# Reordering of the feed-forward operand sums, differences and low-half splits on VectorE in the last down-projection loop

A Trainium2 kernel in raw Bass, reviewed for correctness before it was run.

## The reference

~~~python
import math
import jax, jax.numpy as jnp
from jax import lax
import numpy as np
D_MODEL = 1024
BATCH = 1
SEQ = 512
DEPTH = 1
HEAD_DIM = 64
D_MIX = D_MODEL
D_MOBA = D_MIX // 2
D_RET = D_MIX - D_MOBA
N_HEADS_MOBA = D_MOBA // HEAD_DIM
N_HEADS_RET = D_RET // HEAD_DIM
N_PROJ = 3 * D_MOBA + 4 * D_RET
MOBA_BLOCK = 256
MOBA_TOPK = 3
Q_BLOCK = 128
RET_CHUNK = 256
REL_BUCKETS = 32
REL_MAX_DIST = 128
ROPE_BASE = 10000.0
D_FF = ((8 * D_MODEL // 3 + 255) // 256) * 256
CONV_WIDTH = 3
EPS = 1e-6
NEG = -1e30
kernel_name = 'hybrid_moba_retention_block'
def rmsnorm(x, g):
    xf = x.astype(jnp.float32)
    y = xf * lax.rsqrt(jnp.mean(xf * xf, axis=-1, keepdims=True) + EPS)
    return (y * g.astype(jnp.float32)).astype(x.dtype)
def t5_bucket(rel):
    n = jnp.maximum(rel, 0)
    max_exact = REL_BUCKETS // 2
    n_f = jnp.maximum(n, 1).astype(jnp.float32)
    large = max_exact + (jnp.log(n_f / max_exact) / math.log(REL_MAX_DIST / max_exact)
                         * (REL_BUCKETS - max_exact)).astype(jnp.int32)
    large = jnp.minimum(large, REL_BUCKETS - 1)
    return jnp.where(n < max_exact, n, large)
def moba_attention(q, k, v, rel_bias):
    B, H, S, D = q.shape
    nb = S // MOBA_BLOCK
    n_sel = min(MOBA_TOPK, nb)
    scale = D ** -0.5
    kb = k.reshape(B, H, nb, MOBA_BLOCK, D)
    vb = v.reshape(B, H, nb, MOBA_BLOCK, D)
    k_mean = jnp.mean(kb.astype(jnp.float32), axis=3).astype(k.dtype)
    bias_t = rel_bias.T.astype(jnp.float32)
    head_ix = jnp.arange(H)[None, :, None, None, None]
    blk_pos = jnp.arange(MOBA_BLOCK, dtype=jnp.int32)
    gather = jax.vmap(jax.vmap(lambda blocks, ix: blocks[ix]))
    def one_query_block(i):
        q0 = i * Q_BLOCK
        qi = lax.dynamic_slice_in_dim(q, q0, Q_BLOCK, axis=2)
        t = q0 + jnp.arange(Q_BLOCK, dtype=jnp.int32)
        c = q0 // MOBA_BLOCK
        gate = jnp.einsum('bhqd,bhnd->bhqn', qi, k_mean).astype(jnp.float32)
        gate = jnp.where(jnp.arange(nb) < c, gate, -jnp.inf)
        _, idx = lax.top_k(gate, n_sel)
        valid = idx < c
        k_sel = gather(kb, idx)
        v_sel = gather(vb, idx)
        s_sel = jnp.einsum('bhqd,bhqnkd->bhqnk', qi, k_sel).astype(jnp.float32) * scale
        pos_sel = idx[..., None] * MOBA_BLOCK + blk_pos
        bias_sel = bias_t[head_ix, t5_bucket(t[:, None, None] - pos_sel)]
        s_sel = jnp.where(valid[..., None], s_sel + bias_sel, NEG)
        k_own = lax.dynamic_slice_in_dim(k, c * MOBA_BLOCK, MOBA_BLOCK, axis=2)
        v_own = lax.dynamic_slice_in_dim(v, c * MOBA_BLOCK, MOBA_BLOCK, axis=2)
        rel_own = t[:, None] - (c * MOBA_BLOCK + blk_pos)[None, :]
        s_own = jnp.einsum('bhqd,bhkd->bhqk', qi, k_own).astype(jnp.float32) * scale
        bias_own = bias_t[:, t5_bucket(rel_own)]
        s_own = jnp.where(rel_own >= 0, s_own + bias_own, NEG)
        logits = jnp.concatenate(
            [s_sel.reshape(B, H, Q_BLOCK, n_sel * MOBA_BLOCK), s_own], axis=-1)
        p = jax.nn.softmax(logits, axis=-1).astype(v.dtype)
        p_sel = p[..., :n_sel * MOBA_BLOCK].reshape(B, H, Q_BLOCK, n_sel, MOBA_BLOCK)
        p_own = p[..., n_sel * MOBA_BLOCK:]
        return (jnp.einsum('bhqnk,bhqnkd->bhqd', p_sel, v_sel)
                + jnp.einsum('bhqk,bhkd->bhqd', p_own, v_own))
    outs = lax.map(one_query_block, jnp.arange(S // Q_BLOCK, dtype=jnp.int32))
    return outs.transpose(1, 2, 0, 3, 4).reshape(B, H, S, D)
def rotary(x):
    S, D = x.shape[2], x.shape[3]
    inv = ROPE_BASE ** (-jnp.arange(0, D, 2, dtype=jnp.float32) / D)
    ang = jnp.arange(S, dtype=jnp.float32)[:, None] * inv[None, :]
    cos, sin = jnp.cos(ang), jnp.sin(ang)
    x1, x2 = x[..., :D // 2], x[..., D // 2:]
    return jnp.concatenate([x1 * cos - x2 * sin, x1 * sin + x2 * cos], axis=-1)
def retention(q, k, v, g):
    B, H, S, D = q.shape
    C = RET_CHUNK
    NC = S // C
    qf = rotary(q.astype(jnp.float32))
    kf = rotary(k.astype(jnp.float32)) * (D ** -0.5)
    vf = v.astype(jnp.float32)
    log_gamma = jnp.log(1.0 - 2.0 ** (-5.0 - jnp.arange(H, dtype=jnp.float32)))
    n = jnp.arange(C, dtype=jnp.float32)
    rel = n[:, None] - n[None, :]
    decay_mask = jnp.where(rel >= 0, jnp.exp(jnp.maximum(rel, 0.0)[None] * log_gamma[:, None, None]), 0.0)
    qc = qf.reshape(B, H, NC, C, D)
    kc = kf.reshape(B, H, NC, C, D)
    vc = vf.reshape(B, H, NC, C, D)
    scores = jnp.einsum('bhcnd,bhcmd->bhcnm', qc, kc) * decay_mask[None, :, None]
    y_inner = jnp.einsum('bhcnm,bhcme->bhcne', scores, vc)
    decay_end = jnp.exp((C - 1.0 - n)[None, :] * log_gamma[:, None])
    kv = jnp.einsum('bhcmd,bhcme->bhcde', kc * decay_end[None, :, None, :, None], vc)
    chunk_decay = jnp.exp(C * log_gamma)[None, :, None, None]
    def step(state, kv_c):
        return state * chunk_decay + kv_c, state
    _, r_prev = lax.scan(step, jnp.zeros((B, H, D, D), jnp.float32), jnp.moveaxis(kv, 2, 0))
    r_prev = jnp.moveaxis(r_prev, 0, 2)
    decay_start = jnp.exp((n + 1.0)[None, :] * log_gamma[:, None])
    y_cross = jnp.einsum('bhcnd,bhcde->bhcne', qc, r_prev) * decay_start[None, :, None, :, None]
    y = (y_inner + y_cross).reshape(B, H, S, D)
    mu = jnp.mean(y, axis=-1, keepdims=True)
    var = jnp.mean(jnp.square(y - mu), axis=-1, keepdims=True)
    y = (y - mu) * lax.rsqrt(var + EPS)
    y = y.transpose(0, 2, 1, 3).reshape(B, S, H * D)
    return (jax.nn.silu(g.astype(jnp.float32)) * y).astype(q.dtype)
def setup_inputs(seed: int = 0) -> dict:
    key = jax.random.key(seed)
    ks = jax.random.split(key, 12)
    L = DEPTH
    def nrm(k, shape, scale):
        return jax.random.normal(k, shape, jnp.float32) * scale
    return {
        'x': nrm(ks[0], (BATCH, SEQ, D_MODEL), 1.0),
        'norm_mix_pre': 1.0 + nrm(ks[1], (L, D_MODEL), 0.05),
        'w_in': nrm(ks[2], (L, D_MODEL, N_PROJ), D_MODEL ** -0.5),
        'rel_bias': nrm(ks[3], (REL_BUCKETS, N_HEADS_MOBA), 0.5),
        'w_out': nrm(ks[4], (L, D_MIX, D_MODEL), D_MIX ** -0.5),
        'norm_mix_post': 1.0 + nrm(ks[5], (L, D_MODEL), 0.05),
        'norm_ffn_pre': 1.0 + nrm(ks[6], (L, D_MODEL), 0.05),
        'w_up': nrm(ks[7], (L, D_MODEL, 2 * D_FF), D_MODEL ** -0.5),
        'conv_w': nrm(ks[8], (L, CONV_WIDTH, 2 * D_FF), CONV_WIDTH ** -0.5),
        'conv_b': nrm(ks[9], (L, 2 * D_FF), 0.02),
        'w_down': nrm(ks[10], (L, D_FF, D_MODEL), D_FF ** -0.5),
        'norm_ffn_post': 1.0 + nrm(ks[11], (L, D_MODEL), 0.05),
    }
def reference(x, norm_mix_pre, w_in, rel_bias, w_out, norm_mix_post,
              norm_ffn_pre, w_up, conv_w, conv_b, w_down, norm_ffn_post):
    B, S, _ = x.shape
    S_pad = -(-S // MOBA_BLOCK) * MOBA_BLOCK
    def heads(t, n_heads):
        return t.reshape(B, S_pad, n_heads, HEAD_DIM).transpose(0, 2, 1, 3)
    for l in range(DEPTH):
        h = rmsnorm(x, norm_mix_pre[l])
        proj = jnp.einsum('bsd,dn->bsn', h, w_in[l])
        proj = jnp.pad(proj, ((0, 0), (0, S_pad - S), (0, 0)))
        qa, ka, va, qr, kr, vr, gr = jnp.split(
            proj, np.cumsum([D_MOBA, D_MOBA, D_MOBA, D_RET, D_RET, D_RET])[:].tolist(), axis=-1)
        ya = moba_attention(heads(qa, N_HEADS_MOBA), heads(ka, N_HEADS_MOBA),
                            heads(va, N_HEADS_MOBA), rel_bias)
        ya = ya.transpose(0, 2, 1, 3).reshape(B, S_pad, D_MOBA)
        yr = retention(heads(qr, N_HEADS_RET), heads(kr, N_HEADS_RET),
                       heads(vr, N_HEADS_RET), gr)
        y = jnp.concatenate([ya, yr], axis=-1)[:, :S]
        y = jnp.einsum('bsn,nd->bsd', y, w_out[l])
        x = x + rmsnorm(y, norm_mix_post[l])
        h = rmsnorm(x, norm_ffn_pre[l])
        u = jnp.einsum('bsd,df->bsf', h, w_up[l])
        up = jnp.pad(u, ((0, 0), (CONV_WIDTH - 1, 0), (0, 0)))
        u = conv_b[l] + sum(conv_w[l, j] * up[:, j:j + S] for j in range(CONV_WIDTH))
        a, b = jnp.split(u, 2, axis=-1)
        f = jax.nn.gelu(a, approximate=True) * b
        y = jnp.einsum('bsf,fd->bsd', f, w_down[l])
        x = x + rmsnorm(y, norm_ffn_post[l])
    return x
_drawn_inputs = setup_inputs
def setup_inputs(seed=0):
    import zlib
    import numpy as np
    out = dict(_drawn_inputs(seed))
    spreads = {}
    factors = {'conv_b': 3.396}
    for name, (base, spread) in spreads.items():
        noise = np.random.default_rng([zlib.crc32(name.encode()), seed]).standard_normal(out[name].shape)
        drawn = base * np.exp(spread * noise) if base else spread * noise
        out[name] = __import__('jax').numpy.asarray(drawn.astype(out[name].dtype))
    for name, factor in factors.items():
        out[name] = (out[name] * factor).astype(out[name].dtype)
    return out
~~~

## The kernel before

This version passed the check below.

Parts that the change does not touch are left out, as marked.

~~~python
import math
from contextlib import ExitStack
import concourse.bass as bass
import numpy as np
from concourse import mybir
F32 = mybir.dt.float32
F32R = mybir.dt.float32r
ALU = mybir.AluOpType
ACT = mybir.ActivationFunctionType
AX = mybir.AxisListType
P = 128
SEQ, D = 512, 1024
HD = 64
HEADS = 8
DMIX = HEADS * HD
PAIRS = HEADS // 2
DFF = 2816
FT = DFF // P
KT = D // P
ST = SEQ // P
EPS = 1e-6
BUCKETS, MAX_DIST = 32, 128
VEC = SEQ + P
GROUPS = [1, 0, 2, 4, 3, 5, 6]
KA, QA, VA, KR, QR, VR, GR = range(7)
NU = 7
OUT0 = NU * PAIRS
UP0 = OUT0 + 2 * KT
SWEEP = FT // 2
SLOTS = 4
PLAIN = 2
UP_WHEN = {1: 0, 2: 4, 7: 5, 4: 9, 6: 10, 5: 13, 3: 15}
# ... lines 33 to 36 left out
UP_UNITS = [("plain", 0, j) for j in range(4)] + [u for _, u in sorted(_steady, key=lambda e: e[0]) if u not in _tail] + _tail
UP_AT = {u: n for n, u in enumerate(UP_UNITS)}
EARLY_DOWN = 4
PLAIN_DONE = UP_AT["plain", PLAIN - 1, 3] + 1
UP_LOADS = {1: (0, 0), 4: (1, 1), 2: (0, 1)}
UP_ADDS = {7: (1, 0), 6: (1, 1), 3: (0, 1), 5: (1, 0)}
UP_NEXT = {1: 7, 7: 6, 6: 3, 4: 5}
DOWN0 = UP0 + len(UP_UNITS) - EARLY_DOWN
COUPLES = 6
DOWN_UNITS = [(1, 0), (1, 1), (1, 2), (5, 0), (1, 3), (5, 1), (6, 0), (1, 4), (5, 2), (1, 5), (5, 3),
# ... lines 47 to 49 left out
TAIL_UNITS = 3
DOWN_AT = {u: n for n, u in enumerate(DOWN_UNITS)}
CHAINS = {"x": ((1, (0, 0)), (5, (0, 1)), (6, (1, 1)), (4, (1, 0))),
          "y": ((3, (1, 1)), (7, (0, 1))),
          "z": ((2, (1, 0)),)}
STAGE = {p: (c, k) for c, stages in CHAINS.items() for k, (p, _) in enumerate(stages)}
BLOCK = {p: b for stages in CHAINS.values() for p, b in stages}
CHAIN_ORDER = [(STAGE[p][0], g) for p, g in DOWN_UNITS if STAGE[p][1] == 0]
RAWS = 6
F_EARLY = {(2, 5): (0,), (2, 7): (1,), (2, 8): (2,), (2, 9): (3,), (2, 10): (4,), (5, 9): (5,), ("down", 0): (6,),
           (5, 10): (7,), (3, 10): (8,)}
F_DIFF = {(2, 4): 0, (2, 6): 1, (5, 7): 2, (5, 8): 3}
F_SLOTS = 17
def shares_at(n):
    def upto(k):
        return min(9 if k < 9 else max(k, 10) + min(max(k - 11, 0) // 3, 6), len(DOWN_UNITS))
    return range(upto(n - 1), upto(n))
def pairs_of(g):
    return 2 if g < COUPLES - 1 else 1
def raw_of(n):
    p, g = DOWN_UNITS[n]
# ... lines 71 to 75 left out
def down_n(k):
    return UP0 + UP_AT["down", k] if k < EARLY_DOWN else DOWN0 + k
def unit_of(n):
    if n < UP0:
# ... lines 80 to 105 left out
POOL_TO = 1
# ... lines 107 to 117 left out
def build(nc, x, norm_mix_pre, w_in, rel_bias, w_out, norm_mix_post, norm_ffn_pre, w_up,
          conv_w, conv_b, w_down, norm_ffn_post, rotary, decay, onehot, out):
    ctx = ExitStack()
    with ctx:
        def sb(name, shape, dt=F32):
            return ctx.enter_context(nc.sbuf_tensor(name, shape, dt))
        def sem(name):
            return ctx.enter_context(nc.semaphore(name))
# ... lines 126 to 149 left out
        with ExitStack() as below:
            below.enter_context(nc.sbuf_tensor("rows_below", [P, (FT - 4) * SEQ], F32))
            fy = below.enter_context(nc.sbuf_tensor("fy", [P, 2, SEQ], F32R))
        work = sb("work", [P, 11776])
        with ExitStack() as mixer:
            qsA, ksA, qsR, ksR = [mixer.enter_context(nc.sbuf_tensor(name, [P, 2, SEQ], F32R))
# ... lines 156 to 182 left out
        T_OF = {7: 0, 4: 1, 6: 2, 5: 3}
# ... lines 184 to 229 left out
        banks = ctx.enter_context(nc.psum_tensor("bank", [P, 8, 512], F32))
        bank = [banks[:, b, :] for b in range(8)]
        UNIT_BANK = [0, 1, 0, 1, 0, 1, 7]
        S_BANK, T_BANK, YA_BANK, YR_BANK = (2, 3), (4, 5), 6, 7
        O_BANK = [(0, 1), (5, 6), (2, 3), (4, 7)]
        H_BANK = [(2, 3), (4, 5), (6, 7), (2, 3)] + O_BANK
        UP_BANK = [(0, 1, 5, 6), (2, 3, 4, 7)]
        X_BANK, Y_BANK = [(0, 1), (2, 3), (4, 5)], [6, 7]
# ... lines 238 to 245 left out
        DOWN_BANK = {1: (0, 1), 5: (2, 3), 6: (6, 7), 4: (4, 5), 3: (2, 3), 7: (6, 7), 2: (0, 1)}
# ... lines 247 to 317 left out
        bias_dram = nc.dram_tensor("bias_vectors", (HEADS, VEC), F32, kind="Internal")
# ... lines 319 to 327 left out
        def _(sp):
# ... lines 329 to 384 left out
            for n, (p, g) in enumerate(DOWN_UNITS):
# ... lines 386 to 389 left out
                sp.dma_start(raw_unit(n), w_block(p, g)).then_inc(raw_loaded[c], 16)
                if (p, g) == (1, COUPLES - 1):
                    sp.wait_ge(vtap0, FT)
                    sp.dma_start(gains[:, 1, :], norm_ffn_post[0].partition_broadcast(P)).then_inc(gains3_loaded, 16)
# ... lines 394 to 499 left out
        def _(pe):
# ... lines 501 to 526 left out
            FRONT, BACK = slice(0, SEQ // 2), slice(SEQ // 2, SEQ)
# ... lines 528 to 799 left out
            def down_rows(n, r):
                p, g = DOWN_UNITS[n]
                c = slot_of(down_n(n))
                for kk in range(pairs_of(g)):
                    rows, cols = slice(r * P, r * P + P), slice(kk * 512, kk * 512 + 512)
                    for m in range(3):
                        ins = three(bank[DOWN_BANK[p][r]][:], f_unit(n, 0)[:, kk, rows], f_unit(n, 1)[:, kk, rows],
                                    ws[:, c, 0, cols], ws[:, c, 1, cols], m,
                                    p != 2 and g == 0 and kk == 0 and m == 0,
                                    g == COUPLES - 1 and kk == pairs_of(g) - 1 and m == 2, p == 2)
                return ins
            def down_unit(n):
# ... lines 812 to 814 left out
                for r in range(2):
                    ins = down_rows(n, r)
                    if r == 0 and g == COUPLES - 1:
                        ins.then_inc(first_half, 1)
                ins.then_inc(unit_done, 1)
# ... lines 820 to 835 left out
            for n, (p, g) in enumerate(DOWN_UNITS[:-TAIL_UNITS]):
                if n < EARLY_DOWN:
                    continue
                if g == 0 and p == 6:
# ... lines 840 to 859 left out
        def _(act):
# ... lines 861 to 1160 left out
            def first_copy():
                act.wait_ge(f_ready, FT)
                for r in range(2):
                    act.wait_ge(first_half, 1) if r == 0 else act.wait_ge(unit_done, DOWN0 + DOWN_AT[1, COUPLES - 1] + 1)
                    nc.scalar.activation(first_sum[:, r, :], bank[DOWN_BANK[1][r]][:], ACT.Copy).then_inc(first_copied, 1)
            def fifth_copy():
                act.wait_ge(c11_done, SWEEP - PLAIN)
                act.wait_ge(unit_done, DOWN0 + DOWN_AT[5, COUPLES - 1] + 1)
                for r in range(2):
                    nc.scalar.activation(g_sum[:, r, :], bank[DOWN_BANK[5][r]][:], ACT.Copy).then_inc(fifth_copied, 1)
            SQUARES = ((0, 1), (1, 1), (2, 0), (2, 1), (3, 0), (3, 1), (0, 0), (1, 0))
# ... lines 1172 to 1189 left out
            AHEAD = 4
            for n in range(len(UP_UNITS)):
                if unit_of(UP0 + n + AHEAD)[0] == "down":
                    down_hi(unit_of(UP0 + n + AHEAD)[1])
                else:
                    up_split_hi(n + AHEAD)
                up_post(n)
                if n < 4:
                    blocks_hi(n)
                for m in F_EARLY.get(UP_UNITS[n], ()):
                    f_hi_of(m)
            last = {p: DOWN_AT[p, COUPLES - 1] for p in range(1, 8)}
            for n in range(AHEAD + EARLY_DOWN, len(DOWN_UNITS)):
                down_hi(n)
                if n == AHEAD + EARLY_DOWN:
                    gate_gelu(SWEEP - 1, 0)
                    gate_gelu(SWEEP - 1, 1)
                for m in shares_at(n):
                    f_hi_of(m)
                if n == last[1] + 4:
# ... lines 1210 to 1224 left out
        def _(dve):
# ... lines 1226 to 1447 left out
            h_low(ST + 2)
            h_low(ST + 3)
            def tap(t, j):
                a = 2 * FT * j + t
                return conv[:, a:a + 1]
            def gate_taps(i, r, src):
                c = ca[:, r, :]
                dve.wait_ge(gtap2, 2 * i + r + 1)
                nc.vector.scalar_tensor_tensor(c[:, 1:SEQ], src[:, 0:SEQ - 1], tap(2 * i + r, 1), c[:, 1:SEQ],
                                               ALU.mult, ALU.add).then_inc(gtap1, 1)
                dve.wait_ge(gtap1, 2 * i + r + 1)
                nc.vector.scalar_tensor_tensor(c[:, 2:SEQ], src[:, 0:SEQ - 2], tap(2 * i + r, 0), c[:, 2:SEQ],
                                               ALU.mult, ALU.add).then_inc(gtap0, 1)
            def value_taps(i, r, src):
                c = cb[:, r, :]
                dve.wait_ge(vtap2, 2 * i + r + 1)
                nc.vector.scalar_tensor_tensor(c[:, 1:SEQ], src[:, 0:SEQ - 1], tap(FT + 2 * i + r, 1), c[:, 1:SEQ],
                                               ALU.mult, ALU.add).then_inc(vtap1, 1)
                dve.wait_ge(vtap1, 2 * i + r + 1)
                nc.vector.scalar_tensor_tensor(c[:, 2:SEQ], src[:, 0:SEQ - 2], tap(FT + 2 * i + r, 0), c[:, 2:SEQ],
                                               ALU.mult, ALU.add).then_inc(vtap0, 1)
            def f_tile(i, r):
                dve.wait_ge(gelu_done, 2 * i + r + 1)
                dve.wait_ge(vtap0, 2 * i + r + 1)
                nc.vector.tensor_tensor(fT[:, 2 * i + r, :], ca[:, r, :], cb[:, r, :], ALU.mult).then_inc(f_ready, 1)
            def f_tiles(i):
                dve.wait_ge(gelu_done, 2 * i + 2)
                dve.wait_ge(vtap0, 2 * i + 2)
                nc.vector.tensor_tensor(fT[:, 2 * i:2 * i + 2, :], ca[:], cb, ALU.mult).then_inc(f_ready, 2)
            def up_split_lo(n):
                c = slot_of(UP0 + n)
                dve.wait_ge(w_hi, UP0 + n + 1)
                nc.vector.tensor_tensor(ws[:, c, 1, :], up_raw(UP0 + n), f32(ws[:, c, 0, :]), ALU.subtract).then_inc(w_lo, 1)
            def c11(i):
                dve.wait_ge(p1_kept, i - PLAIN + 1)
                here = both(x_pair(i), 0, 256)
                nc.vector.tensor_tensor(here, here, s1[(i - PLAIN) % 3], ALU.add).then_inc(c11_done, 1)
            def up_sum(n):
                p, i = UP_UNITS[n][:2]
                if p not in (6, 5, 3):
                    return
                done = i - PLAIN
                dve.wait_ge(unit_done, UP0 + n + 1)
                sums = both(x_pair(i), 256, 512)
                if p == 6:
                    dve.wait_ge(p4_kept, done + 1)
                    if done:
                        dve.wait_ge(vtap0, 2 * i)
                    nc.vector.tensor_tensor(vneg[:, :, 0:256], sums, kept4, ALU.add).then_inc(v_left, 1)
                if p == 5:
                    dve.wait_ge(p7_kept, done + 1)
                    nc.vector.tensor_tensor(vneg[:, :, 256:512], sums, kept7[done % 2], ALU.add).then_inc(v_right, 1)
                if p == 3:
                    c11(i)
            def up_post(n):
                p, i = UP_UNITS[n][:2]
                if p == "plain":
                    j = UP_UNITS[n][2]
                    src = bank[UP_BANK[i][j]][:]
                    if j % 2 == 0:
                        gate_taps(i, j // 2, src)
                    else:
                        value_taps(i, j // 2, src)
                        f_tile(i, j // 2)
                    return
                end = i == SWEEP - 1
                if p == 1 and i - 2 >= PLAIN:
                    value_row(i - 2, 0)
                if p == 4 and end:
                    value_row(i - 1, 0)
                if p == 3 and not end:
                    value_row(i, 1)
                if p == "down" and i >= 2:
                    value_row(SWEEP - 1, i - 2)
                if p == 4 and i > PLAIN and not end:
                    gate_row(i - 1, 0)
                if p == 6 and i > PLAIN:
                    gate_row(i - 1, 0 if end else 1)
                if (p, i) == ("down", 0):
                    gate_row(SWEEP - 2, 1)
                if p == 7 and i - 2 >= PLAIN:
                    f_tiles(i - 2)
                if (p, i) == ("down", 1):
                    f_tiles(SWEEP - 2)
            def value_row(i, r):
                value_taps(i, r, vneg[:, r, :])
            def gate_row(i, r):
                gate_taps(i, r, bank[x_pair(i)[r]][:])
            def block_sums(r):
                here = slice(r * P, (r + 1) * P)
                first, second = [bank[b][:].rearrange("p (k c) -> p k c", k=4) for b in H_BANK[ST + 2 + r]]
                t3, t4, t2n, t1n = [t[:, :, here] for t in tF]
                dve.wait_ge(h_kept, 2 * r + 2)
                dve.wait_ge(h_hi, 2 * (ST + 2 + r) + 2)
                nc.vector.tensor_tensor(t1n, hF[:, 0:4, here], first, ALU.subtract).then_inc(t_sum, 1)
                dve.wait_ge(t_sum, 4 * r + 1)
                nc.vector.scalar_tensor_tensor(t2n, second, -1.0, t1n, ALU.mult, ALU.subtract).then_inc(t_sum, 1)
                dve.wait_ge(t_sum, 4 * r + 2)
                nc.vector.scalar_tensor_tensor(t3, t2n, -1.0, hF[:, 0:4, here], ALU.mult, ALU.subtract).then_inc(t_sum, 1)
                nc.vector.scalar_tensor_tensor(t4, t2n, -1.0, hF[:, 4:8, here], ALU.mult, ALU.subtract).then_inc(t_sum, 1)
            def blocks_lo(m):
                p = (7, 4, 6, 5)[m]
                dve.wait_ge(t_hi, m + 1)
                nc.vector.tensor_tensor(t_block(p, 1), tF[m], f32(t_block(p, 0)), ALU.subtract).then_inc(t_lo, 1)
            def f_lo_of(n):
                f_share_lo(n)
                f_sum_of(n)
            def f_share_lo(n):
                g = DOWN_UNITS[n][1]
                dve.wait_ge(f_hi, n + 1)
                nc.vector.tensor_tensor(two(f_unit(n, 1), g), f_operand(n), f32(two(f_unit(n, 0), g)),
                                        ALU.subtract).then_inc(f_lo, 1)
            def f_sum_of(n):
                p, g = DOWN_UNITS[n]
                a11, a12, a21, a22 = f_block(g, 0, 0), f_block(g, 1, 0), f_block(g, 0, 1), f_block(g, 1, 1)
                if p == 5:
                    dve.wait_ge(f_lo, n + 1)
                    nc.vector.tensor_tensor(a11, a21, a11, ALU.add).then_inc(f_sum2, 1)
                if p == 6:
                    dve.wait_ge(f_lo, n + 1)
                    nc.vector.tensor_tensor(a21, a11, a12, ALU.subtract).then_inc(f_sum4, 1)
                if p == 4:
                    dve.wait_ge(f_lo, n + 1)
                    nc.vector.tensor_tensor(a22, a11, a22, ALU.subtract).then_inc(f_sum3, 1)
            def f_difference(g):
                dve.wait_ge(f_ready, min(4 * g + 4, FT))
                nc.vector.tensor_tensor(f_block(g, 0, 1), f_block(g, 1, 1), f_block(g, 0, 1), ALU.subtract).then_inc(f_diff, 1)
            def down_lo(n):
                c, w = slot_of(down_n(n)), 512 * pairs_of(DOWN_UNITS[n][1])
                dve.wait_ge(w_hi, down_n(n) + 1)
                nc.vector.tensor_tensor(ws[:, c, 1, 0:w], raw_unit(n), f32(ws[:, c, 0, 0:w]), ALU.subtract).then_inc(w_lo, 1)
            def rows_wait(p, r):
                if r == 0:
                    dve.wait_ge(first_half, 1 + sorted(range(1, 8), key=lambda q: DOWN_AT[q, COUPLES - 1]).index(p))
                else:
                    dve.wait_ge(unit_done, DOWN0 + DOWN_AT[p, COUPLES - 1] + 1)
            def e_sums():
                for r in range(2):
                    rows_wait(6, r)
                    dve.wait_ge(first_copied, r + 1)
                    nc.vector.tensor_tensor(e_sum[:, r, :], first_sum[:, r, :], bank[DOWN_BANK[6][r]][:],
                                            ALU.subtract).then_inc(e_done, 1)
            def g_sums():
                for r in range(2):
                    dve.wait_ge(fifth_copied, r + 1)
                    dve.wait_ge(e_done, r + 1)
                    nc.vector.tensor_tensor(g_sum[:, r, :], e_sum[:, r, :], g_sum[:, r, :], ALU.add).then_inc(g_done, 1)
            def e4_sums():
                for r in range(2):
                    rows_wait(4, r)
                    dve.wait_ge(g_done, r + 1)
                    nc.vector.tensor_tensor(e_sum[:, r, :], e_sum[:, r, :], bank[DOWN_BANK[4][r]][:],
                                            ALU.add).then_inc(e4_done, 1)
            def add_block(s, half, p, src):
                r = s % 2
                rows_wait(p, r)
                nc.vector.tensor_tensor(block_sum(s, half), src[:, r, :], bank[DOWN_BANK[p][r]][:],
                                        ALU.add).then_inc(block_done, 1)
            SQUARES = ((0, 1), (1, 1), (2, 0), (2, 1), (3, 0), (3, 1), (0, 0), (1, 0))
            def gain(s, half):
                dve.wait_ge(block_sq, SQUARES.index((s, half)) + 1)
                src = bank[DOWN_BANK[2][s]][:] if s < 2 and not half else block_sum(s, half)
                nc.vector.scalar_tensor_tensor(finished(s, half), src, -1.0 if half else 1.0,
                                               gains[:, 1, half * 512:half * 512 + 512],
                                               ALU.mult, ALU.mult).then_inc(down_gained, 1)
            def residual(s, half, gained):
                dve.wait_ge(d_rstd, (2, 3, 0, 1).index(s) + 1)
                dve.wait_ge(down_gained, gained)
                nc.vector.scalar_tensor_tensor(finished(s, half), finished(s, half), rstd[:, 12 + s:13 + s],
                                               xs[:, s, half * 512:half * 512 + 512],
                                               ALU.mult, ALU.add).then_inc(down_added, 1)
            for r in range(2):
                block_sums(r)
            AHEAD = 4
            for n in range(len(UP_UNITS)):
                up_sum(n)
                if unit_of(UP0 + n + AHEAD)[0] == "down":
                    down_lo(unit_of(UP0 + n + AHEAD)[1])
                else:
                    up_split_lo(n + AHEAD)
                up_post(n)
                if n < 4:
                    blocks_lo(n)
                if UP_UNITS[n] in F_DIFF:
                    f_difference(F_DIFF[UP_UNITS[n]])
                for m in F_EARLY.get(UP_UNITS[n], ()):
                    if n + 1 < len(UP_UNITS):
                        f_lo_of(m)
            last = {p: DOWN_AT[p, COUPLES - 1] for p in range(1, 8)}
            late_share, = F_EARLY[UP_UNITS[-1]]
            gate_row(SWEEP - 1, 0)
            gate_row(SWEEP - 1, 1)
            f_share_lo(late_share)
            for n in range(AHEAD + EARLY_DOWN, len(DOWN_UNITS)):
                if n == last[6] + 4:
                    e_sums()
                    g_sums()
                if n == AHEAD + EARLY_DOWN + 1:
                    f_tiles(SWEEP - 1)
                down_lo(n)
                if n == AHEAD + EARLY_DOWN + 2:
                    f_sum_of(late_share)
                    f_difference(COUPLES - 2)
                if n == AHEAD + EARLY_DOWN + 4:
                    f_difference(COUPLES - 1)
                for m in shares_at(n):
                    f_lo_of(m)
                if n == last[4] + 3:
                    e4_sums()
                    dve.wait_ge(gains3_loaded, 16)
                if n == last[3] + 4:
                    for r in range(2):
                        dve.wait_ge(g_done, r + 1)
                        add_block(r, 1, 3, g_sum)
                if n == last[3] + 5:
                    gain(0, 1)
                    gain(1, 1)
                if n == last[7] + 3:
                    for r in range(2):
                        dve.wait_ge(e4_done, r + 1)
                        add_block(2 + r, 0, 7, e_sum)
                        add_block(2 + r, 1, 7, g_sum)
                if n == last[7] + 4:
                    gain(2, 0)
                    gain(2, 1)
                if n == last[7] + 5:
                    gain(3, 0)
                    gain(3, 1)
            for r in range(2):
                residual(2 + r, 0, 2 * r + 3)
                residual(2 + r, 1, 2 * r + 4)
            gain(0, 0)
            residual(0, 1, 7)
            residual(0, 0, 7)
            gain(1, 0)
            residual(1, 1, 8)
            residual(1, 0, 8)
def rotary_table():
    inv = np.float32(10000.0) ** (-np.arange(0, HD, 2, dtype=np.float32) / np.float32(HD))
    ang = (np.arange(SEQ, dtype=np.float32)[None, :] * inv.astype(np.float32)[:, None]).astype(np.float64)
    cos = np.tile(np.cos(ang), (4, 1))
    sin = np.concatenate([-np.sin(ang), np.sin(ang)] * 2, axis=0)
    return np.stack([cos, sin], axis=1).astype(np.float32)
def decay_vectors():
    gamma = 1.0 - 2.0 ** (-5.0 - np.arange(HEADS, dtype=np.float64))
    dist = np.arange(VEC) - (P - 1)
    return np.where(dist >= 0, gamma[:, None] ** np.maximum(dist, 0), 0.0).astype(np.float32) * np.float32(HD ** -0.5)
def bucket_onehot():
    dist = np.arange(VEC) - (P - 1)
    exact = BUCKETS // 2
    far = np.maximum(dist, 1).astype(np.float64)
    large = exact + np.floor(np.log(far / exact) / math.log(MAX_DIST / exact) * (BUCKETS - exact) + 1e-9).astype(np.int64)
    bucket = np.where(dist < exact, dist, np.minimum(large, BUCKETS - 1))
    bucket = np.where(dist < 0, BUCKETS, bucket)
    return (np.arange(BUCKETS + 1)[:, None] == bucket[None, :]).astype(np.float32)
_INS = ["x", "norm_mix_pre", "w_in", "rel_bias", "w_out", "norm_mix_post", "norm_ffn_pre", "w_up",
        "conv_w", "conv_b", "w_down", "norm_ffn_post"]
def kernel(**inputs):
    import numpy as _np
    import concourse.bacc as _bacc
    from concourse import mybir as _mybir
    from concourse.bass_utils import run_bass_kernel_spmd as _run
    nc = _bacc.Bacc("TRN2", target_bir_lowering=False, num_devices=1)
    arrays, args = {}, []
    given = [(name, _np.ascontiguousarray(inputs[name])) for name in _INS]
    given += [("rotary", rotary_table()), ("decay", decay_vectors()), ("onehot", bucket_onehot())]
    for name, a in given:
        arrays[f"in_{name}_dram"] = a
        args.append(nc.dram_tensor(f"in_{name}_dram", a.shape, _mybir.dt.from_np(a.dtype), kind="ExternalInput").ap())
    args.append(nc.dram_tensor("out_0_dram", (1, SEQ, D), _mybir.dt.float32, kind="ExternalOutput").ap())
    build(nc, *args)
    r = _run(nc, [arrays], core_ids=[0])
    return r.results[0]["out_0_dram"]
~~~

## The change

The change gives the low halves of the down-projection's left operand priority on VectorE. In each step of the late loop, `f_lo_of` for the step's shares now comes directly after `down_lo(n)`, so TensorE gets its operands sooner. The in-place block differences for the last two couples follow the shares. The sum left over from the last share of the up sweep moves one step later, because its result is only needed by a later product.

~~~diff
--- before.py
+++ after.py
@@ -1644,15 +1644,16 @@
                     g_sums()
                 if n == AHEAD + EARLY_DOWN + 1:
                     f_tiles(SWEEP - 1)
                 down_lo(n)
+                for m in shares_at(n):
+                    f_lo_of(m)
                 if n == AHEAD + EARLY_DOWN + 2:
+                    f_difference(COUPLES - 2)
+                if n == AHEAD + EARLY_DOWN + 3:
                     f_sum_of(late_share)
-                    f_difference(COUPLES - 2)
                 if n == AHEAD + EARLY_DOWN + 4:
                     f_difference(COUPLES - 1)
-                for m in shares_at(n):
-                    f_lo_of(m)
                 if n == last[4] + 3:
                     e4_sums()
                     dve.wait_ge(gains3_loaded, 16)
                 if n == last[3] + 4:
~~~

## The check

The check is the build for the chip, then a run in the instruction-level simulator with its race detector on. The run must end, and the outputs must be finite and agree with the reference within bounds. The ways it can end:

A. it passes
B. a data race: two accesses to the same memory (SBUF, PSUM or DRAM) that nothing orders, a PSUM bank conflict among them
C. a semaphore race: a wait that different increments can meet, or an increment or clear that is not ordered with a wait and can change what the wait sees
D. deadlock or hang: instructions wait on each other for ever, whether the build finds the cycle, the simulator stops, or the run times out
E. NaN or inf turns up in an output or on the way
F. wrong values: finite, but they differ from the reference by more than the check allows
G. a read of memory that was never written or still holds another tile's data, or an access out of bounds
H. the build refuses the kernel: no space, an operand or instruction that the hardware rules do not allow, or a check of the builder such as low-precision accumulation
I. the chip stops the program with an error

## The review, before the run

Only VectorE program order changes, so what matters is which semaphore counts relied on the old order.

**Trip numbers.** The loop starts at n = 8. `shares_at` gives nothing at 8, share 9 at 9, nothing at 10, share 10 at 11, share 11 at 12, share 12 at 13, and shares 13 and 14 at 14. `late_share` must be 8, because f_lo advances in share order and the loop resumes at 9. Share 8 is (5, 2), share 9 is (1, 5) and share 10 is (5, 3).

**Deadlock.**
- At n = 10 there are no shares, so `f_difference(4)` is not delayed by a share.
- At n = 11, `f_share_lo(10)` waits for f_hi 11. ScalarE's split of (5, 3) should need the fourth difference, issued back at up unit (5, 8).
- At n = 12, share 11 now precedes `f_difference(5)`. A cycle would need share 11 to be (5, 5), but (5, 4) should come first, so (5, 5) is at 12 or later.
- Totals of f_diff, f_lo and f_sum2 are unchanged, and f_diff and f_lo keep their order. No cycle found.

**In-place overwrites.** `f_sum_of(8)` writes a11 of couple 2 after `dve.wait_ge(f_lo, n + 1)`, that is f_lo >= 9. This covers the earlier reader (1, 2). `f_difference(4)` and `f_difference(5)` keep their f_ready waits of 20 and 22. Safe.

**f_sum2, the place that deserves the least trust.** Each p = 5 share executes `nc.vector.tensor_tensor(a11, a21, a11, ALU.add).then_inc(f_sum2, 1)`. All couples share this one counter, so a waiter identifies its couple only by position.

- Before: (5,0), (5,1), then (5,2) at n = 10, then (5,3) from `f_lo_of(10)` at n = 11. Counts 1, 2, 3, 4 meant couples 0, 1, 2, 3.
- After: at n = 11, `f_lo_of(10)` runs first and includes `f_sum_of(10)`. Only then does the moved `f_sum_of(late_share)` run. Count 3 now announces couple 3, and count 4 announces couple 2.

The consumer is the p = 6 split on ScalarE, which reads the new a11. Its code is not shown and not changed. A natural wait is couple + 1, so (6, 2) waits for f_sum2 >= 3. That is now met before the add into a11 of couple 2 has been issued. Nothing in that wait orders ScalarE's read after VectorE's write.

**Can another edge cover it?** If (6, 2) is share 12 to 14, ScalarE reaches it at n = 13 or 14. The slot reuse in `down_hi` there presumably waits for TensorE unit 9 or 10. Those units need f_lo of at most 11, and that increment precedes both sums. f_lo 12, or the f_diff 6 needed by (5, 5), would cover it, since both are issued on VectorE after the late sum. So the hole closes only if (5, 5) or another later VectorE result is consumed before (6, 2), or if (6, 2) is share 15 or later. The visible prefix staggers p = 6 about three units behind p = 5: (5,0) is at 3 and (6,0) at 6. That suggests (6, 2) lies around 12 to 14.

**Likely symptom.** ScalarE is probably two units behind in time, so the values would usually be right. A detector that goes by ordering would still report the read of a11 against the write. Both increments come from one in-order engine, so this is not a semaphore race. (6, 3) waits for 4 and is safe.

**Other areas.** No shape, dtype, PSUM bank or allocation changes. Arithmetic is identical when ordered, and no memory becomes unwritten.

A 0.32, B 0.58, C 0.03, D 0.03, E 0.00, F 0.03, G 0.01, H 0.00, I 0.00.

Forecast: B.

## The result

The version failed with a data race.

~~~text
RaceCondition: Single-core race (core 0)
READ(work) without proper synchronization with prior op WRITE(work) which is DVE instruction #575, but this READ is only synchronized with DVE instructions through #574.
Prior Instruction I-6452 : DVE TensorTensor wait:S[f_lo]>=9 out=[dt.float32@work_set+4096:[[11776, 128], [1024, 2], [1, 256]]] in=[dt.float32@work_set+4352:[[11776, 128], [1024, 2], [1, 256]], dt.float32@work_set+4096:[[11776, 128], [1024, 2], [1, 256]]] op=AluOpType.add  update:S[f_sum2]++1
Current Instruction I-5235 : ACT Activation wait:S[f_sum2]>=3 out=[dt.float32r@yT_set+2560:[[8192, 128], [1, 512]]] in=[dt.float32@work_set+4096:[[11776, 128], [1024, 2], [1, 256]], 0, 1, 0] func=ActivationFunctionType.Copy  update:S[f_hi]++1
~~~

## The repair

A later version passed the same check. Against the failing version:

~~~diff
--- before.py
+++ after.py
@@ -1640,24 +1640,25 @@
             f_share_lo(late_share)
             for n in range(AHEAD + EARLY_DOWN, len(DOWN_UNITS)):
                 if n == last[6] + 4:
                     e_sums()
                     g_sums()
                 if n == AHEAD + EARLY_DOWN + 1:
                     f_tiles(SWEEP - 1)
                 down_lo(n)
                 for m in shares_at(n):
-                    f_lo_of(m)
-                if n == AHEAD + EARLY_DOWN + 2:
+                    f_share_lo(m)
+                    if n == AHEAD + EARLY_DOWN + 3:
+                        f_sum_of(late_share)
+                    f_sum_of(m)
+                if n == AHEAD + EARLY_DOWN + 4:
                     f_difference(COUPLES - 2)
-                if n == AHEAD + EARLY_DOWN + 3:
-                    f_sum_of(late_share)
-                if n == AHEAD + EARLY_DOWN + 4:
+                if n == AHEAD + EARLY_DOWN + 5:
                     f_difference(COUPLES - 1)
                 if n == last[4] + 3:
                     e4_sums()
                     dve.wait_ge(gains3_loaded, 16)
                 if n == last[3] + 4:
                     for r in range(2):
                         dve.wait_ge(g_done, r + 1)
                         add_block(r, 1, 3, g_sum)
                 if n == last[3] + 5:
~~~

## Why

**The rule that broke.** `f_sum2` is one counter for all couples. Every p = 5 share adds one to it through `nc.vector.tensor_tensor(a11, a21, a11, ALU.add).then_inc(f_sum2, 1)`. A waiter can tell the couples apart only by the order in which VectorE issues these sums.

**Trips.** The loop starts at `AHEAD + EARLY_DOWN` = 8. `shares_at` gives share 9 at n = 9, nothing at 10, share 10 at 11 and share 11 at 12. From `DOWN_UNITS`, share 8 is (5, 2) and share 10 is (5, 3). The message's `wait:S[f_lo]>=9` is `dve.wait_ge(f_lo, n + 1)` with n = 8, so the flagged write is the late share's sum, that of couple 2.

**Counts before the change.** (5, 0) and (5, 1) are summed during the up sweep and give 1 and 2. At n = 10 `f_sum_of(late_share)` gives 3. At n = 11 `f_lo_of(10)` gives 4. Count 3 therefore means that couple 2 is done.

**Counts after the change.** At n = 10 no sum is issued: after `down_lo(n)` comes only `f_difference(COUPLES - 2)`. At n = 11 the share loop comes first, and `f_lo_of(10)` includes the sum of (5, 3), which raises `f_sum2` to 3. The `n == AHEAD + EARLY_DOWN + 3` branch then issues couple 2's sum, which raises it to 4. Count 3 now announces couple 3.

**The message.** An ACT copy waits `S[f_sum2]>=3` and reads `work_set+4096` with the same access pattern that the late sum writes. It is ordered with VectorE only through instruction #574, and the write is #575. The adjacent numbers fit the code, where (5, 3)'s sum comes directly before (5, 2)'s. The reader increments `f_hi`, so it is a share's high-half split. It is very likely that of (6, 2), though the message does not name the product.

**The repair.** It replaces `f_lo_of(m)` with its two halves and puts the late sum between them:

- `f_share_lo(m)`
- `if n == AHEAD + EARLY_DOWN + 3:` then `f_sum_of(late_share)`
- `f_sum_of(m)`

At n = 11 there is one share, m = 10. The order is share 10's low half, then couple 2's sum (count 3), then couple 3's sum (count 4). Position and couple agree again, and the unchanged wait for 3 covers the write it needs. This is a cure: the ordering edge exists, and no wait or check was weakened. It still lets share 10's low half go ahead of the leftover sum. On every other trip the two halves together equal `f_lo_of(m)`.

**What is unrelated.** `f_difference(COUPLES - 2)` moves to n = 12 and `f_difference(COUPLES - 1)` to n = 13. They increment `f_diff`, keep their order between themselves, and touch couples 4 and 5. They do not change the `f_sum2` sequence.

**What is not settled.** The parts of the repair were not run separately. By the counting, moving only `f_sum_of(late_share)` between the two halves should suffice (not run). The failing run ends with the race report, so whether any value was wrong is unknown.

## On a chip

It could do harm: the overview page of the Trainium skill says that engines run in parallel and that unsynchronised concurrent access to the same memory is a real hazard. ScalarE released at count 3 could copy couple 2's a11 before or during the add, which would give a finite but wrong high half of the operand. Whether ScalarE reaches that wait early enough to hit the short window is not shown.

## The review in hindsight

The forecast of B was right, and so was the cause. The deciding step was to list which couple each `f_sum2` increment belongs to in both orders: "Count 3 now announces couple 3, and count 4 announces couple 2." From this the review predicted a wait for 3 by the split that reads couple 2's a11, and the message shows that wait and that block.

The review also asked whether some other VectorE result could order the read, and set out what would be needed: a later `f_lo` or `f_diff` count consumed first. The run shows that no such edge existed, since the read was ordered only through #574. Ruling out a semaphore race because both increments come from one in-order engine was sound too. No real flaw appears. The remaining doubts concerned ScalarE's wait and the place of (6, 2) among the shares, which the printed lines do not give.

## What to carry to other kernels

When instructions on one engine are reordered, list every counting semaphore they increment and write down which item each count stands for, before and after. If two increments of one counter trade places, a waiter that picks its item by the earlier of the two counts is released by the wrong producer, although the totals and each data dependence on the producing engine are unchanged. Either keep the increments in item order, as the repair does while still moving the other work ahead, or change the waits to match, and then check every waiter of that counter again for a missing edge or a cycle.
